# A change to a kernel

A Trainium2 kernel in raw Bass. Each change is traced through the code before it is run; then its result is given, and at the end why.

## The inputs

From the reference program:

~~~python
D_MODEL = 1024
BATCH = 1
SEQ = 256
DEPTH = 1
HEAD_DIM = 64
MOBA_HEADS = 8
MOBA_WIDTH = MOBA_HEADS * HEAD_DIM
MOBA_BLOCK = 256
MOBA_TOPK = 3
MOBA_Q_CHUNK = 16
DIFF_HEADS = 4
DIFF_QK_DIM = HEAD_DIM
DIFF_V_DIM = 2 * HEAD_DIM
DIFF_WIDTH = DIFF_HEADS * DIFF_V_DIM
MIX_WIDTH = MOBA_WIDTH + DIFF_WIDTH
IN_SPLITS = (MOBA_WIDTH, MOBA_WIDTH, MOBA_WIDTH,
             DIFF_HEADS * 2 * DIFF_QK_DIM, DIFF_HEADS * 2 * DIFF_QK_DIM, DIFF_WIDTH)
IN_COLS = sum(IN_SPLITS)
ATTN_Q_BLOCK = 128
ROPE_THETA = 10000.0
EPS = 1e-6
NEG_INF = -1e30
PEER_HEADS = 8
PEER_NKEYS = 128
PEER_EXPERTS = PEER_NKEYS * PEER_NKEYS
PEER_DK = 256
PEER_HALF = PEER_DK // 2
PEER_TOPK = 16
PEER_TOK_CHUNK = 128
MEM_LEN = 256
N_BRANCH = 3
MIX_W = D_MODEL // 2
CONV_K = 3
SB_HEADS = 8
SB_HEAD_DIM = MIX_W // SB_HEADS
SB_BLOCK = 128
RET_HEADS = 4
RET_HEAD_DIM = MIX_W // RET_HEADS
RET_CHUNK = 128
XA_HEADS = 4
XA_HEAD_DIM = D_MODEL // XA_HEADS
D_FF = 4 * D_MODEL
ROPE_BASE = 10000.0
def setup_inputs(seed=0):
    out = dict(first_inputs(seed))
    for name, value in second_inputs(seed + 1).items():
        if name != "x":
            out[name + "_2"] = value
    return out
def setup_inputs(seed=0):
    import zlib
    import numpy as np
    out = dict(_drawn_inputs(seed))
    spreads = {}
    factors = {'attn_norm': 3.49,
     'q_norm_moba': 6.968,
     'k_norm_moba': 8.0,
     'q_norm_diff': 8.0,
     'k_norm_diff': 8.0,
     'lambda_k1': 183.936,
     'lambda_q2': 7.039,
     'lambda_k2': 8.0,
     'moba_out_gain': 7.491,
     'diff_out_gain': 8.0,
     'ffn_norm': 8.0,
     'norm_mix_g_2': 3.257,
     'b_gate_2': 8.0,
     'conv_b_2': 7.764,
     'ret_norm_g_2': 8.0,
     'norm_xa_g_2': 8.0,
     'norm_mem_g_2': 8.0,
     'norm_mlp_g_2': 16.607,
     'final_g_2': 21.632,
     'lambda_q1': 64.0}
    for name, (base, spread) in spreads.items():
        noise = np.random.default_rng([zlib.crc32(name.encode()), seed]).standard_normal(out[name].shape)
        drawn = base * np.exp(spread * noise) if base else spread * noise
        out[name] = __import__('jax').numpy.asarray(drawn.astype(out[name].dtype))
    for name, factor in factors.items():
        out[name] = (out[name] * factor).astype(out[name].dtype)
    return out
~~~

## The kernel

This version passes the check below. Parts that the changes do not touch are left out, as marked.

~~~python
from contextlib import ExitStack
import numpy as np
import concourse.bass as bass
from concourse import mybir
F32 = mybir.dt.float32
F32R = mybir.dt.float32r
U32 = mybir.dt.uint32
ALU = mybir.AluOpType
ACT = mybir.ActivationFunctionType
AX = mybir.AxisListType.X
P = 128
D = 1024
KT = D // P
T = 256
TT = T // P
# ... lines 16 to 18 left out
RING = 4
CHUNK = 1024
SC = 384
PEER_H, PEER_K, NKEY = 8, 16, 128
EXPERTS = NKEY * NKEY
UNITS = TT * PEER_H
# ... lines 25 to 35 stand in the diff
N_CHUNKS = 0
for _name, _n in STREAM:
    FIRST[_name] = N_CHUNKS
# ... lines 39 to 54 left out
_c = 0
for _name, _n in [("cos", 256), ("sin", 256), ("decay", 4 * SC), ("mask", SC), ("tri", 128), ("ones", 128)]:
    C3[_name] = (_c, _n)
# ... lines 58 to 64 stand in the diff
NORMS = ["attn", "mem", "ffn", "mix", "xa", "mlp", "final"]
UNSCALED = ("ffn", "xa", "mlp")
SUMS = {_name: sorted(_parts, key=lambda part: part[1]) if _name in UNSCALED else _parts
        for _name, _parts in HALVES.items()}
def plan():
    order = []
    def add(key, chunk=None):
        order.append((key, chunk))
    def norm(name):
        for g in range(4):
            add((name, "hT", g))
    def natural(name, n_cols, kc, first):
        for n in range(n_cols):
            for t in range(TT):
                early = name in BEFORE.values() and n == n_cols - 1 and t == 0
                add((name, n, t), None if early else first + (n + 1) * kc - 1)
    def transposed(name, n, first):
        for c in range(n):
            add((name, c), first + 2 * c + 1)
# ... lines 84 to 87 left out
        for half in range(2):
            add(("qkT", g, half))
    for step in range(12 + 4):
        for keys, _, _ in memory_work(step):
# ... lines 92 to 100 left out
    for keys, _, _ in memory_work(16):
        for key, chunk in keys:
            add(key, chunk)
    for g in range(4):
        add(("mixT", g))
    natural("w_out", 2, 4, FIRST["w_out"])
    norm("ffn")
    for h in range(PEER_H + 1):
        if h < PEER_H:
# ... lines 110 to 118 stand in the diff
    for w in range(2):
        for hp in range(2):
# ... lines 121 to 123 left out
    transposed("in_conv", 6, FIRST["in_conv"])
    for h in range(4):
        add(("rs", h))
    for c in range(6):
        add(("in_gate", c), FIRST["in_gate"] + 2 * c + 1)
# ... lines 129 to 154 left out
    natural("xo", 2, 4, FIRST["xo"])
    norm("mlp")
    transposed("mlp_up", 16, FIRST["mlp_up"])
    natural("mlp_down", 2, 16, FIRST["mlp_down"])
    table, results, last = {}, 0, -1
    for n, (key, chunk) in enumerate(order):
        last = chunk if chunk is not None else last
        results += chunk is None
        table[key] = (n, chunk, results, last)
    return table
DVE_CHUNKS = [FIRST["w_in"] + 3, FIRST["w_in"] + 5]
def sums_before(name, t):
    count = sum(len(HALVES.get(m, "tt")) for m in NORMS[:NORMS.index(name)])
    if name not in HALVES:
        return count + t + 1
# ... lines 170 to 179 stand in the diff
    for name in ("attn", "mem", "mixT", "ffn", "mix", "reT", "sbT", "xa", "xo_h", "mlp"):
        if name in NORMS:
            keys += [(name, "hT", g) for g in range(4)]
        else:
            keys += [(name, g) for g in range(2 if name in ("reT", "sbT") else 4)]
    return {key: i + 1 for i, key in enumerate(keys)}
def build(nc, x_in, mem_in, stream, sub_keys, experts, ffn_rows, c1_in, c2_in, c3_in, fg_in, out):
    at = plan()
    with ExitStack() as ctx:
        sems = {}
        def S(name):
            if name not in sems:
                sems[name] = ctx.enter_context(nc.semaphore(name))
            return sems[name]
        start = -(-nc.sbuf_base // 32) * 32
        place = [0]
        def tensor_at(name, shape, dtype, off):
            return nc.alloc_sbuf_tensor_at(name, [P] + shape, dtype, offset=start + 4 * off)
        def tensor(name, shape, dtype=F32):
            off = place[0]
            place[0] += -(-int(np.prod(shape)) // 8) * 8
            assert start + 4 * place[0] <= nc.sbuf_usable_end
            return tensor_at(name, shape, dtype, off)
        ring = tensor("ring", [RING, CHUNK])
        w_hi = tensor("w_hi", [RING, CHUNK], F32R)
        w_lo = tensor("w_lo", [RING, CHUNK], F32R)
        hT_at = place[0]
        hT_hi = tensor("hT_hi", [KT, T], F32R)
        hT_lo = tensor("hT_lo", [KT, T], F32R)
        xs = tensor("x_res", [TT, D])
        c1 = tensor("c1", [N_C1])
        stat = tensor("stat", [512])
        diag_mem = tensor("diag", [DIAGS * P])
# ... lines 213 to 218 stand in the diff
        hid_hl = tensor_at("hidden_hl", [2, 32, T], F32R, arena_at + 16384)
        banks = [ctx.enter_context(nc.psum_tensor(f"bank{b}", [P, 512], F32)) for b in range(8)]
        slot_loaded = [S(f"slot_loaded{s}") for s in range(RING)]
        bank_evacuated = [S(f"bank_evacuated{b}") for b in range(8)]
        chunk_done, result_done = S("chunk_done"), S("result_done")
        def A(off, n):
            return arena[:, off:off + n]
# ... lines 226 to 236 left out
        ss = {m: stats(2 * TT).rearrange("p (n t) -> p n t", n=2) for m in NORMS}
        rstd = {m: stats(TT) for m in NORMS}
# ... lines 239 to 244 stand in the diff
        qkT = [A(11264 + 1024 * g, 1024).rearrange("p (h t) -> p h t", h=4) for g in range(4)]
        c2 = A(15360, N_C2)
# ... lines 247 to 249 left out
        pT = A(22784, 12 * SC).rearrange("p (m n) -> p m n", m=12)
        att = tiles(A(27392, 2048))
# ... lines 252 to 267 stand in the diff
        top_u = A(14368, 32).bitcast(U32).rearrange("p (w n) -> p w n", w=2)
        top_f = A(14400, 32).rearrange("p (w n) -> p w n", w=2)
# ... lines 270 to 278 left out
        expert_u = A(15616, 256).bitcast(U32)
        gates = A(15872, 256)
# ... lines 281 to 287 stand in the diff
        ebuf = A(3072, 8 * SC).rearrange("p (h n) -> p h n", h=8)
        sv, rq, rk, rv, rg = (tiles(A(6144 + 1024 * i, 1024)) for i in (2, 0, 1, 3, 4))
# ... lines 290 to 295 left out
        gate = A(25472, 6144).rearrange("p (n k t) -> p n k t", n=3, k=KT)
        o_stick, o_ret, rsq = tiles(A(11776, 1024)), tiles(A(12800, 1024)), A(13824, 1024)
        brT = [conv_hl, sb_hl, re_hl]
        merge = A(0, 2048).rearrange("p (k t) -> p k t", k=KT)
# ... lines 300 to 320 left out
        def take(eng, key):
            n, chunk, results, _ = at[key]
            if chunk is None:
                eng.wait_ge(result_done, results)
            else:
                eng.wait_ge(chunk_done, chunk + 1)
# ... lines 327 to 329 left out
        def wait_evacuated(eng, key):
            n = at[key][0]
            eng.wait_ge(bank_evacuated[n % 8], n // 8 + 1)
        def used_by(eng, slot):
            n_tile = PEER_H * PEER_K
            if slot % n_tile == n_tile - 1:
                eng.wait_ge(result_done, at[("y", slot // n_tile, 1)][2])
            else:
                eng.wait_ge(S("slot_used"), slot - slot // n_tile + 1)
# ... lines 339 to 356 left out
        ADDED = {"ffn": "w_out", "mix": "y", "xa": "w_o", "mlp": "xo", "final": "mlp_down"}
        seq = {m: i for i, m in enumerate(NORMS)}
        scaled_seq = {m: i for i, m in enumerate(m for m in NORMS if m not in UNSCALED)}
        kv_park = nc.dram_tensor("kv_park", (P, 8, 512), F32).ap()
        block = ctx.enter_context(nc.Block())
        @block.sync
        def _(sp):
# ... lines 364 to 369 left out
            with sp.Fori(1, N_CHUNKS // RING) as it:
                for s in range(RING):
                    sp.wait_ge(S("lo_made"), it * RING + (s - RING + 1))
                    sp.dma_start(ring[:, s, :], stream[it * RING + s]).then_inc(slot_loaded[s], 16)
# ... lines 374 to 378 left out
        def _(pe):
            def weight(c, cols):
                return w_hi[:, c % RING, cols], w_lo[:, c % RING, cols]
            def wait_weight(c):
                pe.wait_ge(S("lo_made"), c + 1)
            def product(out_, stationary, moving, start, stop):
                pe.matmul(out_, stationary[0], moving[0], start=start, stop=False)
                pe.matmul(out_, stationary[0], moving[1], start=False, stop=False)
                return pe.matmul(out_, stationary[1], moving[0], start=False, stop=stop)
            def natural(name, kc, n, lhs, first, ready=None):
                out_t = [open_bank(pe, (name, n, t)) for t in range(TT)]
                def pair(i, t):
                    for kk in range(2):
                        k = 2 * i + kk
                        mm = product(out_t[t][:, :], [part[:, t * P:(t + 1) * P] for part in lhs(k)],
                                     weight(first + n * kc + i, slice(kk * 512, (kk + 1) * 512)),
                                     k == 0, k == 2 * kc - 1)
                    return mm
                tail = RING if at[(name, n, 0)][1] is None else 0
                for i in range(kc - tail):
                    wait_weight(first + n * kc + i)
                    if ready:
                        ready(i)
                    for t in range(TT):
                        mm = pair(i, t)
                    mm.then_inc(chunk_done, 1)
                if tail:
                    for i in range(kc - tail, kc):
                        wait_weight(first + n * kc + i)
                        mm = pair(i, 0)
# ... lines 409 to 426 stand in the diff
                    mm = pe.transpose(bank[:, i * P:(i + 1) * P], part, ident)
                mm.then_inc(result_done, 1)
            def norm(name, src):
                four = [open_bank(pe, (name, "hT", g)) for g in range(4)]
                for t in range(TT):
                    if name in UNSCALED:
                        for key, tile, _ in nat_keys(ADDED[name]):
# ... lines 434 to 437 left out
                    for g in range(4):
                        for i in range(2):
                            k = 2 * g + i
                            mm = pe.transpose(four[g][:, i * T + t * P:i * T + (t + 1) * P],
                                              src[:, t, k * P:(k + 1) * P], ident)
                        if t == TT - 1:
                            mm.then_inc(result_done, 1)
            def normed(name):
# ... lines 446 to 451 stand in the diff
                natural("w_in", 4, n, h_, FIRST["w_in"], normed("attn") if n == 0 else None)
            norm("mem", memn)
            for g in range(4):
                pe.wait_ge(S("roped"), g + 1)
                for half in range(2):
                    turn(("qkT", g, half), [proj1[g][:, t, p * P:(p + 1) * P]
                                            for p in (2 * half, 2 * half + 1) for t in range(TT)])
            def score(m):
                q, k = (0, 1) if m < 8 else (2, 3)
                pair, r = m % 8 // 2, 64 * (m % 2)
                for g in (q, k):
                    wait_evacuated(pe, ("qkT", g, pair // 2))
                bank = open_bank(pe, ("score", m))
                pe.matmul(bank[:, 0:P], qkT[q][r:r + 64, pair, 0:P], qkT[k][r:r + 64, pair, 0:P],
# ... lines 466 to 481 left out
            for t in range(TT):
                wait_evacuated(pe, ("w_in", 4, t))
                wait_evacuated(pe, ("w_in", 5, t))
            def memory(step):
                for _, name, n in memory_work(step):
# ... lines 487 to 493 stand in the diff
                memory(step)
                if step < 12:
# ... lines 496 to 504 left out
            memory(16)
            pe.wait_ge(S("att_normed"), 1)
# ... lines 507 to 513 stand in the diff
            def sub_scores(h):
                wait_evacuated(pe, ("query", h))
                bank = open_bank(pe, ("sub", h))
# ... lines 517 to 528 stand in the diff
                y_banks = [open_bank(pe, ("y", t, half)) for half in range(2)]
# ... lines 530 to 539 stand in the diff
                    if i < n_tile - 1:
                        mm.then_inc(S("slot_used"), 1)
            norm("mix", xn)
            for n in range(5):
                natural("in_nat", 4, n, h_, FIRST["in_nat"], normed("mix") if n == 0 else None)
# ... lines 545 to 559 left out
            for h in range(8):
                r, pair = 64 * (h % 2), h // 2
# ... lines 562 to 577 left out
            for h in range(8):
# ... lines 579 to 584 left out
                pe.matmul(bank[:, T:SC], tri, ebuf[:, h, T:SC], start=True, stop=True).then_inc(result_done, 1)
            for c in range(6, 12):
                transposed("in_gate", c)
            for q in range(2):
                bank = open_bank(pe, ("so", q))
                for i in range(4):
# ... lines 591 to 596 left out
                    mm = pe.matmul(o[:, 64:128], a[:, T:SC], v[1], start=False, stop=True)
                mm.then_inc(result_done, 1)
# ... lines 599 to 606 left out
            for n in range(3):
# ... lines 608 to 610 left out
                for c in range(2):
                    for half in range(2):
# ... lines 613 to 615 left out
                        for dd in range(2):
                            for k in range(4):
                                mm = product(bank[:, dd * T:(dd + 1) * T],
                                             weight(ch, slice(k * 256 + dd * P, k * 256 + (dd + 1) * P)),
                                             (brT[n][:, 0, k, :], brT[n][:, 1, k, :]), k == 0, k == 3)
                        mm.then_inc(chunk_done, 1)
            for n in range(2):
                natural("w_o", 4, n, h_, FIRST["w_o"], (lambda g: pe.wait_ge(S("merged"), g + 1)) if n == 0 else None)
# ... lines 624 to 629 left out
            for h in range(4):
                bank = open_bank(pe, ("xs", h))
                for t in range(TT):
                    for kk in range(2):
                        mm = pe.matmul(bank[:, t * T:(t + 1) * T], xqT[:, 2 * h + kk, t * P:(t + 1) * P],
                                       mkT[:, 2 * h + kk, :], start=(kk == 0), stop=(kk == 1))
                mm.then_inc(result_done, 1)
            for step in range(5):
# ... lines 638 to 645 left out
                for dd in range(2):
                    for m in range(2):
                        mm = pe.matmul(bank[:, dd * T:(dd + 1) * T],
                                       mv[:, m, (2 * h + dd) * P:(2 * h + dd + 1) * P], xpT[:, h, m, :],
                                       start=(m == 0), stop=(m == 1))
                mm.then_inc(result_done, 1)
            for n in range(2):
                natural("xo", 4, n, h_, FIRST["xo"], (lambda g: wait_evacuated(pe, ("xo_h", g))) if n == 0 else None)
# ... lines 654 to 660 left out
        def _(act):
            own = Own(act, "act_own")
            made = [0]
            def hi_parts(last):
                while made[0] <= min(last, N_CHUNKS - 1):
                    c = made[0]
                    act.wait_ge(slot_loaded[c % RING], 16 * (c // RING + 1))
                    if c >= RING:
                        act.wait_ge(chunk_done, c - RING + 1)
                    nc.scalar.activation(w_hi[:, c % RING, :], ring[:, c % RING, :], ACT.Copy)\
                      .then_inc(S("hi_made"), 1)
                    made[0] += 1
# ... lines 673 to 675 left out
            def copy_out(key, dst, scale=1.0, n=512, last=True, src=None):
                hi_before(key)
                bank = take(act, key)
                ins = nc.scalar.activation(dst, bank[:, 0:n] if src is None else src(bank), ACT.Copy, scale=scale)
                if last:
                    ins.then_inc(evac_sem(key), 1)
            def split_hi(key, dsts, gains=None):
                hi_before(key)
                bank = take(act, key)
                for i, dst in enumerate(dsts):
                    ins = nc.scalar.activation(dst[0], bank[:, i * T:(i + 1) * T], ACT.Copy,
                                               scale=1.0 if gains is None else gains[i])
                ins.then_inc(S("split_hi"), 1)
            def sumsq(name, src, junk, of=range(TT)):
# ... lines 690 to 698 left out
                for i, (n, t) in enumerate(SUMS[name]):
                    if t not in of:
                        continue
                    hi_parts(last - 1 if n == 0 and name != "mix" else last if t == 0 else last + RING - 1)
# ... lines 703 to 705 left out
                    cols = slice(512 * n, 512 * n + 512)
                    nc.scalar.activation(junk[:, t, cols], src[:, t, cols], ACT.Square,
                                         accum_out=ss[name][:, n, t:t + 1]).then_inc(S("sumsq"), 1)
            def sub_out(h):
                hi_before(("sub", h))
                act.wait_ge(S("rstd"), 2 * seq["ffn"] + TT)
                bank = take(act, ("sub", h))
                for t in range(TT):
                    ins = nc.scalar.activation(scores[:, h, t, :, :], bank[:, 256 * t:256 * t + 256], ACT.Copy,
                                               scale=rstd["ffn"][:, t:t + 1])
                ins.then_inc(evac_sem(("sub", h)), 1)
# ... lines 717 to 723 stand in the diff
            norm_out("attn", con("g_attn"))
            for n in range(6):
                for t in range(TT):
                    hi_before(("w_in", n, t))
                    bank = take(act, ("w_in", n, t))
# ... lines 729 to 731 left out
                    else:
                        copy_out(("w_in", n, t), proj1[n][:, t, :])
# ... lines 734 to 740 left out
            for g in range(4):
                for half in range(2):
                    copy_out(("qkT", g, half), qkT[g][:, 2 * half:2 * half + 2, :])
            def exps(m):
                act.wait_ge(S("maxes"), m + 1)
                nc.scalar.activation(pm[:, m, 0:P], pm[:, m, 0:P], ACT.Exp, bias=nmax[:, 2 * m:2 * m + 1],
# ... lines 747 to 759 stand in the diff
                    for m in maps_of(step):
                        exps(m)
                memory_out(step + 2)
                if step >= 1:
# ... lines 764 to 770 stand in the diff
            memory_out(16)
# ... lines 772 to 787 stand in the diff
            def gate_exps(u):
                act.wait_ge(S("gate_args"), u + 1)
# ... lines 790 to 792 left out
            def weigh(slot, count=BATCH):
                act.wait_ge(S("dots"), slot + count)
                g = gelus[:, slot % 16:slot % 16 + count]
                own.link(nc.scalar.activation(g, dots[:, slot:slot + count], ACT.Gelu))
                act.wait_ge(S("gates_ready"), slot // PEER_K + 1)
                for i in range(slot, slot + count):
# ... lines 799 to 801 left out
                for i in range(slot, slot + count):
                    if i >= DIAGS:
                        used_by(act, i - DIAGS)
                    nc.scalar.activation(diag[:, i % DIAGS, :], ident, ACT.Copy,
                                         scale=w_slot[:, i % 16:i % 16 + 1]).then_inc(S("diag_made"), 1)
            for u in range(UNITS):
                if u == 0:
                    for first in range(2):
# ... lines 810 to 815 stand in the diff
                        for i, count in LAST_BATCHES:
                            weigh(i, count)
                    if b == 2 and u + 2 < UNITS:
                        gate_exps(u + 2)
                    if u == PEER_H and b == 3:
                        sumsq("mix", xs, xn, (0,))
            sumsq("mix", xs, xn, (1,))
            for a, first, w in c3_parts:
                act.dma_start(A(a, w), c3_in[:, first:first + w]).then_inc(S("c3_loaded"), 16)
            norm_out("mix", con("g_mix"))
            for n in range(5):
                for t in range(TT):
                    copy_out(("in_nat", n, t), nat2[n][:, t, :])
            for c in range(4):
                copy_out(("in_sqk", c), sqkT[:, c // 2, 2 * (c % 2):2 * (c % 2) + 2, :])
            for w in range(2):
                for hp in range(2):
                    copy_out(("rT", w, hp), rT[w][:, 2 * hp:2 * hp + 2, :])
            for q in range(2):
                hi_parts(LAST["in_sqk"] + RING + 2 * q)
# ... lines 836 to 853 left out
            for h in range(4):
                copy_out(("ro", h), o_ret[:, :, h * P:(h + 1) * P], n=2 * P,
# ... lines 856 to 861 left out
            for q in range(2):
                copy_out(("so", q), o_stick[:, :, 256 * q:256 * q + 256].rearrange("p t (h d) -> p t h d", h=4),
                         src=lambda bank: bank[:, :].rearrange("p (h t d) -> p t h d", h=4, t=TT))
            for g in range(2):
                ks = (2 * g, 2 * g + 1)
                split_hi(("reT", g), [(re_hl[:, 0, k, :], re_hl[:, 1, k, :]) for k in ks],
                         [con("g_ret")[:, k:k + 1] for k in ks])
# ... lines 869 to 874 stand in the diff
            sumsq("xa", xs, xn2, (1,))
            for c in range(4):
                copy_out(("xq", c), xqT[:, 2 * c:2 * c + 2, :])
            for h in range(4):
# ... lines 879 to 881 left out
                for t in range(TT):
                    i = 2 * h + t
                    ins = nc.scalar.activation(xp[:, h, t, :], bank[:, t * T:(t + 1) * T], ACT.Exp,
                                               bias=xmax[:, i:i + 1], scale=score_scale[:, t:t + 1], accum_out=xsum[:, i:i + 1])
                ins.then_inc(evac_sem(("xs", h)), 1)
            for h in range(5):
                if h < 4:
                    copy_out(("xpT", h), xpT[:, h, :, :])
# ... lines 890 to 906 left out
        def _(pool):
# ... lines 908 to 933 left out
            def lo_parts(last):
                last = min(last, N_CHUNKS - 1)
                while made[0] <= last:
                    loops = (last + 1 - made[0]) // RING
                    if made[0] % RING == 0 and loops > 1 and made[0] > max(DVE_CHUNKS):
                        with pool.Fori(made[0] // RING, made[0] // RING + loops) as it:
                            for s in range(RING):
                                lo_part(s, it * RING + s)
                        made[0] += RING * loops
                    elif made[0] in DVE_CHUNKS:
                        pool.wait_ge(S("lo_by_dve"), DVE_CHUNKS.index(made[0]) + 1)
                        i = DVE_CHUNKS.index(made[0])
                        nc.gpsimd.memset(lo_mark[:, i:i + 1], 0.0).then_inc(S("lo_made"), 1)
                        made[0] += 1
                    else:
                        lo_part(made[0] % RING, made[0])
                        made[0] += 1
            own.link(nc.gpsimd.memset(minus_half, -0.5))
            norm("attn")
            for g in range(4):
                lo_parts(FIRST["w_in"] + 4 * (g + 1) - 1 + RING + 1)
                pool.wait_ge(S("head_sums"), g + 1)
# ... lines 956 to 973 stand in the diff
                    in_offset=bass.IndirectOffsetOnAxis(ap=expert_u[:, slot:slot + 1], axis=0))\
                  .then_inc(S(f"rows_landed{b}"), 16)
# ... lines 976 to 981 stand in the diff
            norm_tile("mix", 1)
            lo_parts(FIRST["in_gate"] + 11 + RING + 4)
            pool.wait_ge(S("ret_sums"), 1)
            rsqrt(r_rs, r_ss, 1.0 / 128, S("ret_rstd"))
            for name in ("xa", "mlp", "final"):
                norm(name)
        @block.vector
        def _(dve):
            own = Own(dve, "dve_own")
            v = nc.vector
            def split_lo(key, dsts, gains=None):
                bank = take(dve, key)
                dve.wait_ge(S("split_hi"), split_at[key])
                for i, dst in enumerate(dsts):
                    b = bank[:, i * T:(i + 1) * T]
                    if gains is None:
                        ins = v.tensor_tensor(dst[1], b, dst[0].bitcast(F32), ALU.subtract)
                    else:
                        ins = v.scalar_tensor_tensor(dst[1], b, gains[i], dst[0].bitcast(F32), ALU.mult, ALU.subtract)
                ins.then_inc(evac_sem(key), 1)
            def scaled(name, t, src, dst):
                dve.wait_ge(S("rstd"), 2 * seq[name] + t + 1)
                v.tensor_scalar(dst[:, t, :], src[:, t, :], rstd[name][:, t:t + 1], None, ALU.mult)\
                 .then_inc(S("xn_ready"), 1)
# ... lines 1006 to 1012 stand in the diff
                norm_low(name, gcol)
            def add(key, t, cols):
                bank = take(dve, key)
                if key[0] == "mlp_down":
                    v.scalar_tensor_tensor(xs[:, t, cols], bank[:, :], hidden_scale[:, t:t + 1], xs[:, t, cols],
                                           ALU.mult, ALU.add).then_inc(evac_sem(key), 1)
                    return
                v.tensor_tensor(xs[:, t, cols], xs[:, t, cols], bank[:, :], ALU.add).then_inc(evac_sem(key), 1)
            def add_and_scale(name, finish):
                keys = {(cols.start // 512, t): (key, t, cols) for key, t, cols in nat_keys(ADDED[name])}
                for i, part in enumerate(HALVES[name]):
                    add(*keys[part])
                    if finish and all(p in HALVES[name][:i + 1] for p in ((0, part[1]), (1, part[1]))):
                        for n in range(2):
                            wait_evacuated(dve, keys[n, part[1]][0])
# ... lines 1028 to 1060 left out
            for g in range(4):
# ... lines 1062 to 1067 left out
                for t in range(TT):
# ... lines 1069 to 1078 left out
                    v.tensor_tensor(o2[:, :, :, 32:64], qt[:, :, :, 0:32],
                                    sg[:, :, 32:64].unsqueeze(1).to_broadcast([P, nh, w, 32]), ALU.mult)\
                     .then_inc(evac_sem(("w_in", g, t)), 1)
                for t in range(TT):
                    wait_evacuated(dve, ("w_in", g, t))
# ... lines 1084 to 1134 left out
            v.tensor_reduce(o_ss[:, 0:16].rearrange("p (t h) -> p t h", t=TT),
                            xn[:, :, 0:512].rearrange("p t (h n) -> p t h n", n=64), AX, ALU.add)\
             .then_inc(S("att_sums"), 1)
            v.tensor_reduce(o_ss[:, 16:24].rearrange("p (t h) -> p t h", t=TT),
                            xn[:, :, 512:1024].rearrange("p t (h n) -> p t h n", n=128), AX, ALU.add)\
# ... lines 1140 to 1145 left out
            own.link(v.tensor_tensor(a0, a0, r0.unsqueeze(3).to_broadcast([P, 2, 8, 64]), ALU.mult))
            v.tensor_tensor(a1, a1, r1.unsqueeze(3).to_broadcast([P, 2, 4, 128]), ALU.mult)\
# ... lines 1148 to 1154 stand in the diff
            for t in range(TT):
                dve.wait_ge(S("rstd"), 2 * seq["ffn"] + t + 1)
                own.mark(v.scalar_tensor_tensor(xn[:, t, :], xs[:, t, :], rstd["ffn"][:, t:t + 1], gain_rows,
# ... lines 1158 to 1165 left out
            def select(u):
                t, h = u // PEER_H, u % PEER_H
                wait_evacuated(dve, ("sub", h))
# ... lines 1169 to 1198 left out
            def finish_gates(u):
                dve.wait_ge(S("gate_exps"), u + 1)
                own.link(v.reciprocal(grec[:, u:u + 1], gsum[:, u:u + 1]))
# ... lines 1202 to 1212 stand in the diff
            def mix_add(t):
                for n in range(2):
                    add(*mix[n, t])
            def mix_scale(t):
                for n in range(2):
                    wait_evacuated(dve, mix[n, t][0])
                scaled("mix", t, xs, xn)
# ... lines 1220 to 1223 left out
            for u in range(UNITS):
                for k in range(PEER_K):
                    if k == PEER_K // 2 and u + 2 < UNITS:
# ... lines 1227 to 1314 left out
            for g in range(2):
                ks = (2 * g, 2 * g + 1)
# ... lines 1317 to 1321 left out
            for n in range(3):
                for c in range(2):
                    for half in range(2):
# ... lines 1325 to 1329 left out
                        if n == 0:
                            wait_evacuated(dve, ("in_gate", (n * KT + k) // 2))
                            v.tensor_tensor(merge[:, k:k + 2, :], bank[:, :].rearrange("p (k t) -> p k t", k=2), g2,
                                            ALU.mult).then_inc(evac_sem(key), 1)
                        else:
                            wait_evacuated(dve, ("in_gate", (n * KT + k) // 2))
                            wait_evacuated(dve, ("branch", n - 1, c, half))
# ... lines 1337 to 1347 left out
            dve.wait_ge(S("rstd"), 2 * seq["xa"] + TT)
            own.link(v.tensor_scalar(score_scale, rstd["xa"], 1.0 / 16, None, ALU.mult))
# ... lines 1350 to 1370 left out
            dve.wait_ge(S("rstd"), 2 * seq["mlp"] + TT)
            own.link(v.tensor_tensor(hidden_scale, rstd["mlp"], rstd["mlp"], ALU.mult))
            def to_output(t):
                dve.wait_ge(S("rstd"), 2 * seq["final"] + t + 1)
                dve.wait_ge(S("fg_loaded"), 16)
                v.scalar_tensor_tensor(y_out[:, t, :], xs[:, t, :], rstd["final"][:, t:t + 1], fgain,
                                       ALU.mult, ALU.mult).then_inc(S("y_ready"), 1)
            add_and_scale("final", to_output)
def natural_chunks(w):
    k, n = w.shape
    w = w.reshape(k // 256, 2, P, n // 512, 512)
    return w.transpose(3, 0, 2, 1, 4).reshape(-1, P, CHUNK)
# ... lines 1383 to 1414 left out
def kernel(**inputs):
# ... lines 1416 to 1419 left out
    w_in, w_in_2 = a["w_in"][0], a["w_in_2"][0]
    h = 512
    cut = [w_in[:, h * i:h * i + h] for i in (0, 1, 3, 4, 2, 5)]
    seg = [w_in_2[:, h * i:h * i + h] for i in range(10)]
    cb, cc, ch, sq, sk, sv, rq, rk, rv, rg = seg
    parts = {
        "w_in": natural_chunks(np.concatenate(cut, 1)),
        "w_out": natural_chunks(a["w_out"][0]),
        "query": transposed_chunks(a["peer_query"][0]),
        "in_nat": natural_chunks(np.concatenate([rq, rk, sv, rv, rg], 1)),
        "in_sqk": transposed_chunks(np.concatenate([sq, sk], 1)),
        "in_conv": transposed_chunks(np.concatenate([cb, cc, ch], 1)),
        "in_gate": transposed_chunks(w_in_2[:, 10 * h:]),
# ... lines 1433 to 1439 stand in the diff
        "mlp_down": natural_chunks(a["w_down_2"][0]),
    }
    for name, n in STREAM:
# ... lines 1443 to 1445 left out
        np.eye(P, dtype=f), rows(np.arange(P, dtype=f)), columns(a["attn_norm"]), columns(a["ffn_norm"]),
# ... lines 1447 to 1470 left out
~~~

## The check

Each version is built for the chip and then run in the instruction-level simulator with its race detector on. The run must end, and the outputs must be finite and agree with the reference within bounds. A version can fail by a data race, a semaphore race, a deadlock, NaN or inf, wrong values, a read of memory that it has not written, or a refusal by the build. The simulator fills memory that was never written with NaN and refuses most reads of bytes that still belong to an earlier tile.

## Change 1, to the kernel above

~~~diff
--- before.py
+++ after.py
@@ -25,11 +25,15 @@
 SLOTS = UNITS * PEER_K
 BATCH = 4
 GATHERS = 13
+VALUES_AT = 32
 DIAGS = 8
 LAST_BATCHES = [(SLOTS - 4, 2), (SLOTS - 2, 1), (SLOTS - 1, 1)]
 FIRST_LO = 10
 FIRST_GATHERS = 8
-STREAM = [("w_in", 24), ("xk", 8), ("xv", 8), ("w_out", 8), ("query", 16),
+BUFFER = [s % 11 if s < 55 else (s - 44) % GATHERS for s in range(SLOTS)]
+USES = [BUFFER[:s + 1].count(BUFFER[s]) for s in range(SLOTS)]
+EARLIER = [max((i for i in range(s) if BUFFER[i] == BUFFER[s]), default=None) for s in range(SLOTS)]
+STREAM = [("w_in", 24), ("xk", 8), ("xv0", 4), ("w_out", 8), ("query", 16), ("xv1", 4),
           ("in_nat", 20), ("in_sqk", 8), ("in_conv", 12), ("in_gate", 24), ("branch", 12), ("w_o", 8),
           ("xq", 8), ("xo", 8), ("mlp_up", 32), ("mlp_down", 32)]
 FIRST = {}
@@ -58,7 +62,7 @@
     _c += _n
 N_C3 = _c
 LAST = {_name: FIRST[_name] + _n - 1 for _name, _n in STREAM}
-BEFORE = {"ffn": "w_out", "mix": "query", "xa": "w_o", "mlp": "xo", "final": "mlp_down"}
+BEFORE = {"ffn": "w_out", "mix": "xv1", "xa": "w_o", "mlp": "xo", "final": "mlp_down"}
 HALVES = {"mix": [(0, 0), (1, 0), (0, 1), (1, 1)]}
 for _name in ("ffn", "xa", "mlp", "final"):
     HALVES[_name] = [(0, 0), (0, 1), (1, 0), (1, 1)]
@@ -110,9 +114,12 @@
             add(("query", h), FIRST["query"] + 2 * h + 1)
         if h > 0:
             add(("sub", h - 1))
-    for t in range(TT):
-        for half in range(2):
-            add(("y", t, half))
+    for half in range(2):
+        add(("y", 0, half))
+    for key, chunk in values(1):
+        add(key, chunk)
+    for half in range(2):
+        add(("y", 1, half))
     norm("mix")
     natural("in_nat", 5, 4, FIRST["in_nat"])
     transposed("in_sqk", 4, FIRST["in_sqk"])
@@ -170,10 +177,11 @@
     return count + 1 + max(i for i, (_, tile) in enumerate(SUMS[name]) if tile == t)
 def maps_of(unit):
     return [unit] if unit < 8 else [8 + 2 * (unit - 8), 9 + 2 * (unit - 8)]
-MEMORY_STEPS = {("xk", 0): 4, ("xk", 1): 6, ("xk", 2): 8, ("xk", 3): 12, ("xv", 0): 13, ("xv", 1): 16}
+MEMORY_STEPS = {("xk", 0): 2, ("xk", 1): 5, ("xk", 2): 8, ("xk", 3): 12, ("xv", 0): 16}
+def values(n):
+    return [(("xv", n, t), LAST[f"xv{n}"]) for t in range(TT)]
 def memory_work(step):
-    return [([((name, n), FIRST[name] + 2 * n + 1)] if name == "xk" else
-             [((name, n, t), FIRST[name] + 4 * n + 3) for t in range(TT)], name, n)
+    return [([((name, n), FIRST[name] + 2 * n + 1)] if name == "xk" else values(n), name, n)
             for (name, n), at_step in MEMORY_STEPS.items() if at_step == step]
 def split_order():
     keys = []
@@ -213,6 +221,7 @@
         arena_at = place[0]
         arena = tensor("arena", [32768])
         late_rows = tensor_at("late_rows", [2 * KT * T], F32, hT_at)
+        first_hT = tensor_at("first_hT", [2, KT, T], F32R, arena_at + 2048)
         conv_hl = tensor_at("conv_hl", [2, 4, T], F32R, arena_at + 23424)
         sb_hl = tensor_at("stick_hl", [2, 4, T], F32R, arena_at + 21376)
         re_hl = tensor_at("ret_hl", [2, 4, T], F32R, arena_at + 14848)
@@ -239,6 +248,8 @@
         minus_half = stats(24)
         lo_mark = stats(2)
         hT = [(hT_hi[:, k, :], hT_lo[:, k, :]) for k in range(KT)]
+        hT_1 = [(first_hT[:, 0, k, :], first_hT[:, 1, k, :]) for k in range(KT)]
+        hT_of = {m: hT_1 if m == "ffn" else hT for m in NORMS}
         xn = tiles(A(0, 2048))
         proj1 = [tiles(A(2048 + 1024 * g, 1024)) for g in range(6)]
         qn, t1, t2 = A(8192, 1024), A(9216, 1024), A(10240, 1024)
@@ -252,16 +263,15 @@
         cosg = [A(29440 + 256 * g, 256) for g in range(4)]
         sing = [A(30464 + 256 * g, 256) for g in range(4)]
         mem, memn = tiles(A(22784, 2048)), tiles(A(24832, 2048))
-        stage = [A(8192 + 512 * i, 512) for i in range(6)] + [A(29440 + 512 * i, 512) for i in range(2)]
+        stage = [A(8192 + 512 * i, 512) for i in range(6)] + [A(7168 + 512 * i, 512) for i in range(2)]
         hd_ss = [stats(16) for _ in range(4)]
         hd_rs = [stats(16) for _ in range(4)]
         nmax, psums, prec = stats(32), stats(32), stats(32)
         lam = stats(8)
         o_ss, o_rs = stats(24), stats(24)
         ghead = stats(8)
-        gain_rows = A(2048, 1024)
-        dot_junk = [A(2048, 1024), A(3072, 1024)]
-        queryT = A(4096, 4096).rearrange("p (h w t) -> p h w t", h=8, w=2)
+        gain_rows = A(31488, 1024)
+        queryT = A(6144, 1024).rearrange("p (h w t) -> p h w t", h=2, w=2)
         subk = A(8192, 2048).rearrange("p (j n) -> p j n", j=16)
         scores = A(10240, 4096).rearrange("p (h t w n) -> p h t w n", h=8, t=TT, w=2)
         top_s = A(14336, 32).rearrange("p (w n) -> p w n", w=2)
@@ -281,7 +291,7 @@
         dots = A(16128, 256)
         neg_best, gsum, grec = stats(UNITS), stats(UNITS), stats(UNITS)
         diag = diag_mem[:, :].rearrange("p (b n) -> p b n", b=DIAGS)
-        rows_buf = [A(16384 + 2048 * i, 2048) for i in range(8)] + [A(4096 + 2048 * i, 2048) for i in range(3)] \
+        rows_buf = [A(16384 + 2048 * i, 2048) for i in range(8)] + [A(2048, 2048), A(4096, 2048), A(8192, 2048)] \
             + [late_rows[:, 2048 * i:2048 * i + 2048] for i in range(2)]
         assert len(rows_buf) == GATHERS
         z2 = A(0, 8 * SC).rearrange("p (h n) -> p h n", h=8)
@@ -409,18 +419,18 @@
                     mm.then_inc(result_done, 1)
                     for i in range(kc - tail, kc):
                         pair(i, 1).then_inc(chunk_done, 1)
-            def transposed_into(out_, c, ready=None):
+            def transposed_into(out_, c, ready, rhs):
                 for k in range(KT):
                     if ready and k % 2 == 0:
                         ready(k // 2)
-                    mm = product(out_, weight(c, slice(k * P, (k + 1) * P)), h_(k), k == 0, k == KT - 1)
+                    mm = product(out_, weight(c, slice(k * P, (k + 1) * P)), rhs(k), k == 0, k == KT - 1)
                 mm.then_inc(chunk_done, 1)
-            def transposed(name, pair, ready=None):
+            def transposed(name, pair, ready=None, rhs=lambda k: hT[k]):
                 bank = open_bank(pe, (name, pair))
                 for j in range(2):
                     c = FIRST[name] + 2 * pair + j
                     wait_weight(c)
-                    transposed_into(bank[:, j * T:(j + 1) * T], c, ready if j == 0 else None)
+                    transposed_into(bank[:, j * T:(j + 1) * T], c, ready if j == 0 else None, rhs)
             def turn(key, parts):
                 bank = open_bank(pe, key)
                 for i, part in enumerate(parts):
@@ -446,6 +456,8 @@
                 return lambda g: wait_evacuated(pe, (name, "hT", g))
             def h_(k):
                 return hT[k]
+            def h_1(k):
+                return hT_1[k]
             pe.wait_ge(S("c1_loaded"), 16)
             norm("attn", xn)
             for n in range(6):
@@ -487,7 +499,7 @@
                     if name == "xk":
                         transposed(name, n)
                     else:
-                        natural(name, 4, n, h_, FIRST[name])
+                        natural(name, 4, n, h_, FIRST[f"xv{n}"] - 4 * n)
             for g in range(4):
                 normed("mem")(g)
             for step in range(16):
@@ -507,7 +519,7 @@
             for g in range(4):
                 turn(("mixT", g), [att[:, t, k * P:(k + 1) * P] for k in (2 * g, 2 * g + 1) for t in range(TT)])
             for n in range(2):
-                natural("w_out", 4, n, h_, FIRST["w_out"],
+                natural("w_out", 4, n, h_1, FIRST["w_out"],
                         (lambda g: wait_evacuated(pe, ("mixT", g))) if n == 0 else None)
             norm("ffn", xs)
             pe.wait_ge(S("subk_loaded"), 16)
@@ -517,12 +529,12 @@
                 for t in range(TT):
                     for w in range(2):
                         i = 2 * t + w
-                        mm = pe.matmul(bank[:, i * P:(i + 1) * P], queryT[:, h, w, t * P:(t + 1) * P],
+                        mm = pe.matmul(bank[:, i * P:(i + 1) * P], queryT[:, h % 2, w, t * P:(t + 1) * P],
                                        subk[:, 2 * h + w, :], start=True, stop=True)
                 mm.then_inc(result_done, 1)
             for h in range(PEER_H + 1):
                 if h < PEER_H:
-                    transposed("query", h, normed("ffn") if h == 0 else None)
+                    transposed("query", h, normed("ffn") if h == 0 else None, h_1)
                 if h > 0:
                     sub_scores(h - 1)
             for t in range(TT):
@@ -530,10 +542,12 @@
                 n_tile = PEER_H * PEER_K
                 for i in range(n_tile):
                     slot = t * n_tile + i
+                    if slot == VALUES_AT:
+                        natural("xv", 4, 1, h_, FIRST["xv1"] - 4)
                     pe.wait_ge(S("diag_made"), slot + 1)
                     for half in range(2):
                         mm = pe.matmul(y_banks[half][:, :], diag[:, slot % DIAGS, :],
-                                       rows_buf[slot % GATHERS][:, D + 512 * half:D + 512 * half + 512],
+                                       rows_buf[BUFFER[slot]][:, D + 512 * half:D + 512 * half + 512],
                                        start=(i == 0), stop=(i == n_tile - 1))
                         if i == n_tile - 1:
                             mm.then_inc(result_done, 1)
@@ -717,7 +731,7 @@
             def norm_out(name, gcol):
                 for g in range(4):
                     ks = (2 * g, 2 * g + 1)
-                    split_hi((name, "hT", g), [hT[k] for k in ks], [gcol[:, k:k + 1] for k in ks])
+                    split_hi((name, "hT", g), [hT_of[name][k] for k in ks], [gcol[:, k:k + 1] for k in ks])
             act.dma_start(c1[:, :], c1_in).then_inc(S("c1_loaded"), 16)
             sumsq("attn", xs, xn)
             act.wait_ge(S("c1_loaded"), 16)
@@ -747,13 +761,16 @@
                                      accum_out=psums[:, 2 * m:2 * m + 1])
                 nc.scalar.activation(pm[:, m, P:SC], pm[:, m, P:SC], ACT.Exp, bias=nmax[:, 2 * m + 1:2 * m + 2],
                                      accum_out=psums[:, 2 * m + 1:2 * m + 2]).then_inc(S("exps"), 1)
+            def park(keys, name, n):
+                for i, (key, _) in enumerate(keys):
+                    piece = n if name == "xk" else 4 + 2 * i + n
+                    place = stage[n if name == "xk" else 4 + 2 * n + i]
+                    copy_out(key, place)
+                    wait_evacuated(act, key)
+                    act.dma_start(kv_park[:, piece, :], place).then_inc(S("kv_parked"), 16)
             def memory_out(step):
                 for keys, name, n in memory_work(step):
-                    for i, (key, _) in enumerate(keys):
-                        piece = n if name == "xk" else 4 + 2 * i + n
-                        copy_out(key, stage[piece])
-                        wait_evacuated(act, key)
-                        act.dma_start(kv_park[:, piece, :], stage[piece]).then_inc(S("kv_parked"), 16)
+                    park(keys, name, n)
             act.wait_ge(S("roped"), 4)
             for step in range(13):
                 if step < 12:
@@ -764,7 +781,7 @@
                     u = step - 1
                     copy_out(("pT", u), pT[:, u, :], n=SC)
             memory_out(15)
-            hi_parts(LAST["xv"])
+            hi_parts(LAST["xv0"])
             for u in range(4, 12):
                 wait_evacuated(act, ("pv", u))
             nc.scalar.activation(xn, att, ACT.Square).then_inc(S("att_squares"), 1)
@@ -772,16 +789,18 @@
             act.wait_ge(S("head_gain"), 1)
             for g in range(4):
                 ks = (2 * g, 2 * g + 1)
-                split_hi(("mixT", g), [hT[k] for k in ks], [ghead[:, k:k + 1] for k in ks])
+                split_hi(("mixT", g), [hT_1[k] for k in ks], [ghead[:, k:k + 1] for k in ks])
+            act.wait_ge(S("kv_parked"), 16 * 6)
+            act.dma_start(subk, sub_keys).then_inc(S("subk_loaded"), 16)
+            act.dma_start(gain_rows, ffn_rows).then_inc(S("gain_loaded"), 16)
             sumsq("ffn", xs, xn, (0,))
             norm_out("ffn", con("g_ffn"))
             sumsq("ffn", xs, xn, (1,))
-            act.wait_ge(S("kv_parked"), 16 * 8)
-            act.dma_start(subk, sub_keys).then_inc(S("subk_loaded"), 16)
-            act.dma_start(gain_rows, ffn_rows).then_inc(S("gain_loaded"), 16)
             for h in range(PEER_H + 1):
                 if h < PEER_H:
-                    copy_out(("query", h), queryT[:, h, :, :])
+                    if h >= 2:
+                        wait_evacuated(act, ("sub", h - 2))
+                    copy_out(("query", h), queryT[:, h % 2, :, :])
                 if h > 0:
                     sub_out(h - 1)
             hi_parts(LAST["query"] + RING)
@@ -810,6 +829,9 @@
                         gate_exps(first)
                 for b in range(PEER_K // BATCH):
                     slot = u * PEER_K + b * BATCH
+                    if slot == VALUES_AT + 4 * BATCH:
+                        park(values(1), "xv", 1)
+                        hi_parts(LAST["xv1"] + RING)
                     if slot < SLOTS - BATCH:
                         weigh(slot)
                     else:
@@ -869,6 +891,7 @@
             act.wait_ge(S("conv_ready"), 1)
             for g in range(2):
                 split_hi(("sbT", g), [(sb_hl[:, 0, k, :], sb_hl[:, 1, k, :]) for k in (2 * g, 2 * g + 1)])
+            act.wait_ge(S("kv_parked"), 16 * 8)
             act.dma_start(A(8192, 4096), kv_park.rearrange("p i n -> p (i n)")).then_inc(S("kv_loaded"), 16)
             sumsq("xa", xs, xn2, (0,))
             norm_out("xa", con("g_xa"))
@@ -956,18 +979,20 @@
                 rsqrt(hd_rs[g], hd_ss[g], 1.0 / 64, S("head_rstd"))
             lo_parts(LAST["w_in"])
             norm("mem")
-            lo_parts(LAST["xv"])
+            lo_parts(LAST["xv0"])
             pool.wait_ge(S("att_sums"), 2)
             rsqrt(o_rs[:, 0:16], o_ss[:, 0:16], 1.0 / 64, S("att_rstd"))
             rsqrt(o_rs[:, 16:24], o_ss[:, 16:24], 1.0 / 128, S("att_rstd"))
             norm("ffn")
             lo_parts(FIRST["query"] + FIRST_LO - 1)
             def gather(slot):
-                u, b = slot // PEER_K, slot % GATHERS
+                u, b = slot // PEER_K, BUFFER[slot]
                 pool.wait_ge(S("experts_ready"), u + 1)
-                if slot >= GATHERS:
-                    used_by(pool, slot - GATHERS)
-                elif slot >= 8:
+                if EARLIER[slot] is not None:
+                    used_by(pool, EARLIER[slot])
+                elif b >= 11:
+                    pool.wait_ge(chunk_done, LAST["xv1"] + 1)
+                elif b >= 8:
                     wait_evacuated(pool, ("sub", PEER_H - 1))
                 nc.gpsimd.indirect_dma_start(
                     out=rows_buf[b], out_offset=None, in_=experts,
@@ -976,6 +1001,8 @@
             for slot in range(SLOTS):
                 if slot == FIRST_GATHERS:
                     lo_parts(LAST["query"] + RING)
+                if slot == VALUES_AT + 3 * PEER_K:
+                    lo_parts(LAST["xv1"] + RING)
                 if slot == (PEER_H + 2) * PEER_K:
                     norm_tile("mix", 0)
                 gather(slot)
@@ -1006,7 +1033,7 @@
             def norm_low(name, gcol):
                 for g in range(4):
                     ks = (2 * g, 2 * g + 1)
-                    split_lo((name, "hT", g), [hT[k] for k in ks], [gcol[:, k:k + 1] for k in ks])
+                    split_lo((name, "hT", g), [hT_of[name][k] for k in ks], [gcol[:, k:k + 1] for k in ks])
             def norm(name, src, dst, gcol):
                 for t in range(TT):
                     scaled(name, t, src, dst)
@@ -1148,7 +1175,7 @@
              .then_inc(S("att_normed"), 1)
             for g in range(4):
                 ks = (2 * g, 2 * g + 1)
-                split_lo(("mixT", g), [hT[k] for k in ks], [ghead[:, k:k + 1] for k in ks])
+                split_lo(("mixT", g), [hT_1[k] for k in ks], [ghead[:, k:k + 1] for k in ks])
             add_and_scale("ffn", None)
             norm_low("ffn", con("g_ffn"))
             dve.wait_ge(S("gain_loaded"), 16)
@@ -1202,11 +1229,9 @@
                 g = gates[:, 16 * u:16 * u + 16]
                 v.tensor_scalar(g, g, grec[:, u:u + 1], None, ALU.mult).then_inc(S("gates_ready"), 1)
             def dot(slot):
-                b = slot % GATHERS
-                dve.wait_ge(S(f"rows_landed{b}"), 16 * (slot // GATHERS + 1))
-                if slot >= 2:
-                    dve.wait_ge(S("dots"), slot - 1)
-                v.tensor_tensor_reduce(out=dot_junk[slot % 2], in0=xn[:, slot // (PEER_H * PEER_K), :], in1=rows_buf[b][:, 0:D],
+                b = BUFFER[slot]
+                dve.wait_ge(S(f"rows_landed{b}"), 16 * USES[slot])
+                v.tensor_tensor_reduce(out=rows_buf[b][:, 0:D], in0=xn[:, slot // (PEER_H * PEER_K), :], in1=rows_buf[b][:, 0:D],
                                        scale=1.0, scalar=0.0, op0=ALU.mult, op1=ALU.add,
                                        accum_out=dots[:, slot:slot + 1]).then_inc(S("dots"), 1)
             mix = {(cols.start // 512, t): (key, t, cols) for key, t, cols in nat_keys("y")}
@@ -1433,7 +1458,8 @@
         "branch": np.concatenate([transposed_chunks(w) for w in a["w_branch_2"][0]]),
         "w_o": natural_chunks(a["w_o_2"][0]),
         "xk": transposed_chunks(a["w_xkv_2"][0][:, :D]),
-        "xv": natural_chunks(a["w_xkv_2"][0][:, D:]),
+        "xv0": natural_chunks(a["w_xkv_2"][0][:, D:D + 512]),
+        "xv1": natural_chunks(a["w_xkv_2"][0][:, D + 512:]),
         "xq": transposed_chunks(a["w_xq_2"][0]),
         "xo": natural_chunks(a["w_xo_2"][0]),
         "mlp_up": transposed_chunks(a["w_up_2"][0]),
~~~

### Trace

1. Hunks, in order.
- Constants: VALUES_AT, BUFFER, USES and EARLIER appear; STREAM splits xv into xv0 (4 chunks) and xv1 (4, after query).
- BEFORE["mix"] becomes xv1. In the plan, xv1's two keys sit between the y banks of tile 0 and tile 1.
- MEMORY_STEPS, values() and memory_work: xk at steps 2, 5, 8, 12; xv0 at 16.
- first_hT at arena 2048..6143. hT_1/hT_of serve mixT and ffn.
- stage[6], stage[7] move to 7168..8191. gain_rows moves to 31488..32511. queryT shrinks to two heads at 6144..7167. dot_junk goes.
- rows_buf[8..10] become 2048, 4096, 8192.
- PE: rhs argument, w_out and query on h_1, xv1 at slot 32, BUFFER index.
- ACT: park(); kv_parked waits become 96 before subk and 128 before the kv load; queryT reuse wait; park of xv1 at slot 48.
- Pool: gather waits, lo_parts at slot 80. DVE: in-place dot. Host: split weights.

2. Buffer rotation. Slots 0..54 use s % 11, so slot 54 has buffer 10. Slot 55 gives 11, 56 gives 12, 57 gives 0, whose EARLIER is 44. Slots 0..10 and 55, 56 have no EARLIER. USES counts landings per buffer, so `16 * USES[slot]` gives 16 for slot 55, and for slot 57 the sixth use (0, 11, 22, 33, 44, 57), 96. A reuse waits for its EARLIER slot, so two gathers of one buffer are never in flight together. The counts agree.

3. Do the first gathers write memory still being read? Buffers 8 and 9 cover first_hT and buffer 10 covers subk. `wait_evacuated(pool, ("sub", PEER_H - 1))` follows PE's last query product and last subk read; matmuls complete in program order, as the Trainium skill's TensorE page states. Buffers 11 and 12 cover hT, still the normed memory; `pool.wait_ge(chunk_done, LAST["xv1"] + 1)` puts them after its last reader.

4. In-place dot: out and in1 are both columns 0:D, while PE reads D onwards. Diag for the slot is made only after `act.wait_ge(S("dots"), slot + count)`, and reuse waits for PE's use of that diag. The next gather therefore follows the dot, and the removed two-slot dots wait guarded only the deleted junk tiles.

5. xv1 on PE. `natural("xv", 4, 1, h_, FIRST["xv1"] - 4)` starts at FIRST["xv1"], with n * kc = 4. The key's chunk is not None, so tail is 0. xv1's lo parts come from `lo_parts(LAST["query"] + RING)` at gather slot 8, exactly four chunks past query; ACT's hi parts for them precede the slot loop. PE at slot 32 therefore finds its weights.

6. Deadlock at slot 48? Before it ACT made diag 47, which waits for PE's use of slot 39, after xv1 in PE order. xv1 needs no later ACT work. Its banks succeed sub4 and q6 eight keys back (order q6, sub5, q7, sub6, sub7, y, y, xv), all evacuated earlier. ACT then makes four in_nat hi parts, whose ring slots free once xv1's lo parts exist. Pool's slot 80 needs those hi parts, and ACT does not need slot 80 to reach 48. No cycle.

7. Banks: y of tile 0 holds two banks open while xv1 uses the next two, so no accumulation group shares a bank. Key order in the plan matches PE order. mix's four hT keys follow sub6, sub7, y00, y01.

8. Memory steps. Six parks occur before the peer (xk 4, xv0 2), so `16 * 6` equals every DMA then issued. Stages 0..5 span 8192..11263 and qkT begins at 11264. The step 2 park occurs in ACT's step 0, after `act.wait_ge(S("roped"), 4)`; PE reaches memory(2) with the same two-step lead as the former step 4. The PE loop body is left out, so exact needs at steps 0 and 1 are not shown.

9. first_hT and the rest. 2048..6143 held proj1[0..3], whose last readers are the qkT transposes, evacuated long before mixT. ffn's hT_1 write follows PE's ffn transposes, which follow w_out. queryT h % 2 waits for sub h-2, evacuated by ACT itself one trip before. gain_rows overlaps rows_buf[7] (30720..32767); slot 7 waits for experts_ready, which DVE gives after the gain product. sing[3] ends at 31487. Anything else above 31488 in left-out lines cannot be seen.

10. The stages of xv1. `place = stage[... 4 + 2 * n + i]` gives stage[6] and stage[7], 7168..7679 and 7680..8191. ACT copies there, waits for its own copy, and issues `act.dma_start(kv_park[:, piece, :], place).then_inc(S("kv_parked"), 16)`. Who writes 7168..8191 next? `sv, rq, rk, rv, rg = (tiles(A(6144 + 1024 * i, 1024)) for i in (2, 0, 1, 3, 4))` puts rk at 7168..8191, exactly these bytes. The in_nat weights are concatenated rq, rk, sv, rv, rg, and ACT writes them with `copy_out(("in_nat", n, t), nat2[n][:, t, :])`. nat2's definition is left out, but rk must be filled in this phase.

11. What orders the DMA's read before rk's write? The wait on 128 stands at `act.wait_ge(S("kv_parked"), 16 * 8)` before the kv load, after the in_nat copies, retention, stick and sbT. The earlier wait is 96 and counts only the first six. Between park and in_nat the printed ACT lines wait on dots, gates, diag use, chunk_done, slot_loaded, result_done and ACT's own marks, none raised by these DMAs. `wait_evacuated(act, key)` covers the copy into the stage, not the DMA out of it. Being issued by ACT gives no order: the Trainium skill's DMA page makes the completion semaphore the ordering an author has. The c3 loads behind it on the queue raise c3_loaded, and no printed ACT line waits for that before rk's copies.

12. Does the former code share the gap? There stages 6 and 7 lay at 29440 and a wait for all eight (128) preceded subk; the change moved the stages and lowered that wait. The later 128 orders the DRAM write before the DRAM read only.

13. Ranking. The riskiest access is rk's write over stage[6..7] against the two parking DMAs, with no printed wait between. In time the DMA is far ahead, so values would come out right, yet nothing orders the pair, and a detector working on ordering reports it on every schedule. The reservation is nat2 and left-out ACT lines, or a detector that looks only at overlap in time. Everything else closed, so the forecast is a data race.

Verdict before the run: it fails with a data race (chance of passing: 33 in 100).

### Result

The version failed with a data race.

~~~text
RaceCondition: Single-core race (core 0)
WRITE(arena_58) without proper synchronization with prior op READ(arena_58) that updates kv_parked to 112, but this WRITE only waited on kv_parked >= 96. The prior op is SDMA packets on HWDGE queue of Activation (qActDynamicHW) engines 0,1,2,3,4,5,6,7,8,9,10,11,12,13,14,15 (#9 on engine 0).
Prior Instruction I-6869 : ACT DMACopy wait:S[bank_evacuated0]>=14 out=[dt.float32@kv_park_set+2560:[[4096, 128], [1, 512]]] in=[dt.float32@arena_58_set+7168:[[32768, 128], [1, 512]]] queue=qActDynamicHW mode=Copy oob_is_err=True cce_op=AluOpType.bypass single_packet=False ant_dge_precooked=True  update:S[kv_parked]+=16
Current Instruction I-7842 : ACT Activation wait:S[chunk_done]>=72 out=[dt.float32@arena_58_set+7168:[[32768, 128], [1, 512]]] in=[dt.float32@bank2_set:[[512, 128], [1, 512]], 0, 1, 0] func=ActivationFunctionType.Copy  update:S[bank_evacuated2]++1
~~~

## Trying a fix

Step 11 found it. I-6869 is xv1's park for tile 0 (piece 5, `kv_parked` to 112); I-7842 is rk's copy at `chunk_done` 72, covered only by 96. Tile 1's pair needs 128. Waiting before the c3 loads covers both, and any c3 write there.

~~~diff
--- before.py
+++ after.py
@@ -843,4 +843,5 @@
                         sumsq("mix", xs, xn, (0,))
             sumsq("mix", xs, xn, (1,))
+            act.wait_ge(S("kv_parked"), 16 * 8)
             for a, first, w in c3_parts:
                 act.dma_start(A(a, w), c3_in[:, first:first + w]).then_inc(S("c3_loaded"), 16)
~~~

All eight parks are issued before this wait, so 128 is reached without further work from ACT and no cycle arises. It is the full total, so both stage reads have ended before either rk copy. The later wait for 128 stays, harmless. The remaining risk is a second fault after the in_nat copies, where left-out lines reuse memory that the change moved; the printed reuses there are ordered through PE and `dots`, so a pass is likely. Chance of passing: 86 in 100.

The patched version passed the check.

The patched version passed the check; it was not run on a chip. The run confirms that 128 is reached at the new place, without deadlock, and that no further fault appears. The patch cures the fault and keeps the change. The c3 loads, ACT's copies for the mix norm and rq's copies now stand behind the wait too, where the reported pair needs only a wait just before rk's copies. The definition of `c3_parts` is left out; if a part lay on the two stages, the wait before the c3 loads would cover it too. The later wait for 128 is redundant.

## Why change 1 failed

The deciding rule comes from the Trainium skill's DMA page: only the full completion count shows that a DMA has finished, and issue by the same engine does not replace that wait.

Before the change the wait for `16 * 8` ahead of the subk load covered every park, and the two stages lay at 29440, away from rk.

On a chip the same order is missing, but about 200 expert slots lie between, so harm there is unlikely and not run.

The trace in hindsight. The forecast of a data race was right. Steps 10 and 11 decided it, and both hold.

Step 10 rested on the left-out definition of nat2; the message settles it, since the write lands at 7168 with chunk_done 72. Step 13's reservation about a detector that looks only at overlap in time is also settled: the report speaks of the awaited count.

Step 8's PE loop body, and step 9's experts_ready order and reads above 31488, rested on left-out lines, so "Everything else closed" in step 13 claimed too much; the patched version keeps those lines and passes. The trace named no second fault, and the run showed none.

To carry over. When a staging buffer moves, or some of its outgoing DMAs are postponed past a semaphore wait, find the next writer of the bytes and check that a wait for the full count of those DMAs comes before it, on its own engine or on one whose later signal it awaits. That an engine issued the DMAs does not order its later compute instructions behind them.
